# A change to a kernel

A Trainium2 kernel in raw Bass. Each change is traced through the code before it is run; then its result is given, and at the end why.

## The inputs

From the reference program:

~~~python
D_MODEL = 1024
BATCH = 1
SEQ = 512
DEPTH = 2
DEC_BATCH = 1
DEC_SEQ = 32
PAST_LEN = 256
CHUNK = 64
HEAD_DIM = 64
N_HEADS_A = 8
N_HEADS_B = 8
WIDTH_A = N_HEADS_A * HEAD_DIM
WIDTH_B = N_HEADS_B * HEAD_DIM
MIX_WIDTH = WIDTH_A + WIDTH_B
IDX_HEADS = 8
IDX_DIM = 64
TOPK_MAX = 256
Q_BLOCK = 128
N_BUCKETS = 32
T5_MAX_DISTANCE = 128
D_FF = 2816
CONV_WIDTH = 3
EPS = 1e-6
PROJ_SPLITS = (WIDTH_A, WIDTH_A, WIDTH_A, WIDTH_B, WIDTH_B, WIDTH_B, IDX_HEADS * IDX_DIM, IDX_DIM, IDX_HEADS)
PROJ_WIDTH = 3 * WIDTH_A + 3 * WIDTH_B + IDX_HEADS * IDX_DIM + IDX_DIM + IDX_HEADS
kernel_name = "hybrid_stickbreaking_dsa_convffn_step"
_drawn_inputs = setup_inputs
def setup_inputs(seed: int = 0) -> dict:
    key = jax.random.key(seed)
    ks = jax.random.split(key, 20)
    f32 = jnp.float32
    nrm = lambda k, shape, s=1.0: jax.random.normal(k, shape, f32) * s
    return {
        "x_prompt": nrm(ks[0], (BATCH, SEQ, D_MODEL)),
        "x_sample": nrm(ks[1], (DEC_BATCH, DEC_SEQ, D_MODEL)),
        "cache_a_k": nrm(ks[2], (DEPTH, DEC_BATCH, PAST_LEN, N_HEADS_A, HEAD_DIM)),
        "cache_a_v": nrm(ks[3], (DEPTH, DEC_BATCH, PAST_LEN, N_HEADS_A, HEAD_DIM)),
        "cache_b_k": nrm(ks[4], (DEPTH, DEC_BATCH, PAST_LEN, N_HEADS_B, HEAD_DIM)),
        "cache_b_v": nrm(ks[5], (DEPTH, DEC_BATCH, PAST_LEN, N_HEADS_B, HEAD_DIM)),
        "cache_idx_k": nrm(ks[6], (DEPTH, DEC_BATCH, PAST_LEN, IDX_DIM)),
        "state_ffn_conv": nrm(ks[7], (DEPTH, DEC_BATCH, CONV_WIDTH - 1, 2 * D_FF)),
        "rel_bias": nrm(ks[8], (N_BUCKETS, N_HEADS_B), 0.5),
        "norm1": 1.0 + nrm(ks[9], (DEPTH, D_MODEL), 0.01),
        "w_in": nrm(ks[10], (DEPTH, D_MODEL, PROJ_WIDTH), D_MODEL ** -0.5),
        "q_norm": 1.0 + nrm(ks[11], (DEPTH, HEAD_DIM), 0.01),
        "k_norm": 1.0 + nrm(ks[12], (DEPTH, HEAD_DIM), 0.01),
        "w_out": nrm(ks[13], (DEPTH, MIX_WIDTH, D_MODEL), MIX_WIDTH ** -0.5),
        "norm2": 1.0 + nrm(ks[14], (DEPTH, D_MODEL), 0.01),
        "w_up": nrm(ks[15], (DEPTH, D_MODEL, 2 * D_FF), D_MODEL ** -0.5),
        "conv_w": nrm(ks[16], (DEPTH, CONV_WIDTH, 2 * D_FF), CONV_WIDTH ** -0.5),
        "conv_b": nrm(ks[17], (DEPTH, 2 * D_FF), 0.01),
        "w_down": nrm(ks[18], (DEPTH, D_FF, D_MODEL), D_FF ** -0.5),
    }
def setup_inputs(seed=0):
    import zlib
    import numpy as np
    out = dict(_drawn_inputs(seed))
    spreads = {}
    factors = {'q_norm': 8.0, 'k_norm': 6.074, 'norm2': 3.924, 'conv_b': 4.445}
    for name, (base, spread) in spreads.items():
        noise = np.random.default_rng([zlib.crc32(name.encode()), seed]).standard_normal(out[name].shape)
        drawn = base * np.exp(spread * noise) if base else spread * noise
        out[name] = __import__('jax').numpy.asarray(drawn.astype(out[name].dtype))
    for name, factor in factors.items():
        out[name] = (out[name] * factor).astype(out[name].dtype)
    return out
~~~

## The kernel

This version passes the check below. Parts that the changes do not touch are left out, as marked.

~~~python
from contextlib import ExitStack
import math
import numpy as np
import concourse.bass as bass
from concourse import mybir
F32 = mybir.dt.float32
F32R = mybir.dt.float32r
BF16 = mybir.dt.bfloat16
ALU = mybir.AluOpType
ACT = mybir.ActivationFunctionType
P = 128
DM, SEQ, DEPTH, DEC, PAST = 1024, 512, 2, 32, 256
CHUNK, HD, NH, IDX_HEADS = 64, 64, 8, 8
DFF = 2816
EPS = 1e-6
N_BUCKETS, T5_MAX = 32, 128
TOK = SEQ + DEC
HALF = TOK // 2
KT = DM // P
PAIRS = NH // 2
QB = SEQ // P
KS = PAST + DEC
SKB = 3
TOPK_P = min(256, SEQ // 4)
TOPK_S = min(256, (PAST + DEC) // 4)
FT = DFF // P
PARTS = [8, 8, FT - 16]
UFT = 2 * FT
BIG = float(2.0 ** 100)
OUTSIDE = -3.0e38
TAKEN = -3.35e38
TAKEN_MAX = -3.2e38
EARLY = 3
AHEAD = KT - 2
X_CHUNKS = 4
LINE = 640
REL0 = 511
ZCAP = 40.0
COLS = [SEQ - c * P for c in range(QB)]
WOFF = [sum((b + 1) * P for b in range(c)) for c in range(QB + 1)]
def t5_bucket_of(rel):
    half, exact = N_BUCKETS // 2, N_BUCKETS // 4
    base = half if rel > 0 else 0
    n = abs(rel)
    if n < exact:
        return base + n
    large = exact + int(np.float32(np.log(np.float32(n / exact)) / np.float32(math.log(T5_MAX / exact)))
                        * np.float32(half - exact))
    return base + min(large, half - 1)
def constants():
    k, q = np.arange(P)[:, None], np.arange(P)[None, :]
    ident = (k == q)
    f = np.stack([ident, np.ones((P, P)), (k // HD == q // HD), (k + q == P - 1)]).astype(np.float32)
    neg = np.stack([-(k >= q).astype(np.float32), -np.ones((P, P))]).astype(np.float32)
    rep = (k % DEC == q % DEC) & (k < DEC)
    b = np.stack([ident, np.where(k >= q, -BIG, 0.0), rep]).astype(np.float32)
    hot = np.zeros((N_BUCKETS, LINE), np.float32)
    for r in range(LINE):
        hot[t5_bucket_of(r - REL0), r] = 1.0
    return f, neg, b, hot
class Events:
    def __init__(self, sem, keys, by=1):
        by_layer = keys if isinstance(keys, dict) else {l: keys for l in range(DEPTH)}
        self.sem = sem
        self.nth = {}
        for l in range(DEPTH):
            for k in by_layer[l]:
                assert (l, k) not in self.nth
                self.nth[(l, k)] = (len(self.nth) + 1) * by
        self.total = len(self.nth) * by
    def at(self, layer, key):
        return self.nth[(layer, key)]
    def last(self, layer, key):
        return self.nth[(layer - 1, key)]
def product(kind, i):
    return [("G", kind, i, 0), ("G", kind, i, 1)]
B_TILES = [(2 * p + e, b) for p in range(PAIRS) for b in range(QB) for e in range(2)] + [("s", 0), ("s", 1)]
def a_phase():
    fill = [("aq", 1), ("ak", 1), ("aq", 2), ("ak", 2), ("aq", 3), ("ak", 3), ("bv", 0), ("bv", 1), ("bv", 2)]
    halves = [half for u in fill for half in product(*u)]
    turn, leave = [("T", "av", PAIRS - 1), ("T", "ak", 0)], []
    def take():
        half = halves.pop(0)
        if half[3] == 1:
            leave.append(("E", *half[1:3]))
        return [half]
    def left():
        unit = leave.pop(0)
        if unit[1] in ("ak", "bv"):
            turn.append(("T", *unit[1:]))
        return [unit]
    def turned():
        return [turn.pop(0)] if turn else []
    s = []
    for h in range(NH - 2):
        s += [("AZ", h), ("AP", h)] + ([("AW", h // 2 - 1)] if h % 2 == 0 and h else []) + take() + take() + left() + [("TOPK", 1 + h % 2), ("AS", h)]
        s += (turned() if h % 2 == 0 else []) + [("AX", h)] + (turned() if h % 2 == 0 else [])
        s += take() + (left() if h % 2 else [])
        if h == NH - 3:
            s += turned()
    assert not halves and not leave
    bq, bk, bq1 = product("bq", 0), product("bk", 0), product("bq", 1)
    s += [("AZ", 6), ("AP", 6), ("AW", 2)] + turn + [bq[0], bq[1], ("E", "bq", 0), ("S", "bq", 0), ("AS", 6), ("AX", 6)]
    s += [("N", "bq", 0), ("Y", "bq", 0), bk[0], ("M", "bq", 0), ("W", "bq", 0), ("AZ", 7), ("AP", 7), bk[1], bq1[0]]
    s += [("E", "bk", 0), ("S", "bk", 0), ("TOPK", 1), ("AS", 7), ("AX", 7), ("N", "bk", 0), ("Y", "bk", 0), ("TOPK", 1)]
    s += [("ASZ",), ("AW", 3), bq1[1], ("ASP",), ("E", "bq", 1), ("ASS",), ("M", "bk", 0), ("W", "bk", 0), ("S", "bq", 1), product("bk", 1)[0], ("ASV",)]
    return s
def b_phase():
    n = len(B_TILES) // 2
    first, half, after = ({j: [] for j in range(n + 1)} for _ in range(3))
    for q in range(PAIRS - 1):
        p, j = q + 1, QB * q
        k = product("bk", p)
        first[j] += [("BR", j)]
        half[j] += (k[0:1] if q else []) + [("N", "bq", p), ("Y", "bq", p)]
        first[j + 1] += [("M", "bq", p), ("W", "bq", p), ("BR", j + 1)]
        half[j + 1] += [k[1], ("E", "bk", p)]
        after[j + 1] += [("S", "bk", p)]
        first[j + 2] += [("N", "bk", p), ("BR", j + 2), ("Y", "bk", p), ("M", "bk", p), ("W", "bk", p)]
        first[j + 3] += [("T", "bk", p - 1), ("BR", j + 3)]
        if p < PAIRS - 1:
            later = product("bq", p + 1)
            half[j + 2] += [later[0]]
            half[j + 3] += [later[1], ("E", "bq", p + 1)]
            after[j + 3] += [("S", "bq", p + 1)]
    last = QB * (PAIRS - 1)
    value = product("bv", PAIRS - 1)
    half[last - 2] += [value[0]]
    half[last] += [value[1], ("E", "bv", PAIRS - 1)]
    first[last + 1] += [("T", "bk", PAIRS - 1), ("T", "bv", PAIRS - 1)]
    half[last + 2] += [("G", "wo", 0, 0)]
    half[last + 4] += [("G", "wo", 1, 0)]
    for j in range(last, n):
        first[j] += [("BR", j)]
    for j in (0, 4, 4, 8, 8):
        first[j] += [("TOPK", 1)]
    for j in (3, 3, 7, 7):
        after[j] += [("TOPK", 1)]
    for p, j in enumerate((1, 1, 5, 9)):
        after[j] += [("QS", p)]
    for j in range(KT // 2):
        after[(9, 11, 11, 12)[j]] += [("O", j)]
    s = []
    for j in range(n + 1):
        if j < n:
            s += [("BL", j), ("BX", 2 * j), ("BX", 2 * j + 1)]
        s += first[j] + half[j]
        if j >= 2 and B_TILES[2 * j - 4][1] == QB - 1:
            s += [("BV", (j - 2) // QB)]
        if j:
            s += [("BT", 2 * j - 2), ("BT", 2 * j - 1)]
        s += after[j]
    s += [("BV", "s")]
    return s
def layer_steps(l):
    halves = product("ik", 0)
    norm = [("R", 1), ("Y", "R", 1), ("M", "R", 1), ("E", "ik", 0)]
    s = [("LK", "i"), halves[0], halves[1], ("LG",)]
    s += product("iq", 0) + norm if l == 0 else norm + product("iq", 0)
    s += [("E", "iq", 0)] + product("iq", 1) + [("E", "iq", 1), ("kci",), ("LK", "a"), ("T", "ik", 0), ("IDX", 0, 0)]
    for p, unit in enumerate((("iq", 2), ("iq", 3), ("av", 0))):
        halves = product(*unit)
        s += [halves[0], ("IDX", p, 1), halves[1], ("E", *unit), ("IDX", p + 1, 0)]
    halves = product("av", 1)
    s += [("kc", "a"), ("LK", "b"), halves[0], ("IDX", PAIRS - 1, 1), halves[1]]
    flips = [[("flip", i) for i in range(a, b)] if l == 0 else [] for a, b in ((0, 4), (4, 8), (8, 10))]
    s += [("T", "av", 0), ("E", "av", 1), ("TOPK", 1)] + flips[0]
    s += product("av", 2) + [("T", "av", 1), ("E", "av", 2), ("kc", "b"), ("LK", "p"), ("TOPK", 1)] + flips[1]
    s += product("aq", 0) + flips[2] + [("T", "av", 2), ("E", "aq", 0), ("TOPK", 1)] + product("ak", 0) + [("E", "ak", 0), ("TOPK", 1)]
    s += product("av", 3) + [("E", "av", 3), ("par",), ("TOPK", 1)]
    s += a_phase()
    s += b_phase()
    s += [("O", j) for j in range(KT // 2, KT)]
    s += [("G", "wo", 0, 1), ("E", "wo", 0), ("X", 2, 0), ("G", "wo", 1, 1), ("E", "wo", 1), ("X", 2, 1)]
    for m in range(2, KT):
        s += product("wo", m) + [("E", "wo", m), ("X", 2, m)]
    f = 0
    for part, n in enumerate(PARTS):
        for j in range(n):
            if f + j == 0:
                s += product("ua", 0) + [("R", 2), ("Y", "R", 2), ("M", "R", 2), ("E", "ua", 0)]
            elif j:
                s += product("ua", f + j) + [("E", "ua", f + j)]
            s += product("ug", f + j) + [("E", "ug", f + j)]
            if j < n - 1:
                s += [("F", f + j)]
        f += n
        last = part == len(PARTS) - 1
        if not last:
            s += product("ua", f) + [("F", f - 1), ("E", "ua", f)]
        else:
            s += [("F", f - 1)]
        down = [product("wd", part * KT + m) for m in range(KT)]
        if last:
            down[0:2] = [[down[0][0], down[1][0], down[0][1]], [down[1][1]]]
        for m in range(KT):
            s += down[m]
            if last and l == DEPTH - 1 and m:
                s += [("YT", m - 1)]
            s += [("E", "wd", part * KT + m)]
            if last and m < AHEAD:
                s += [("X", 1, m)] if l < DEPTH - 1 else []
            if last and m == 2:
                s += [("tail",)]
    return s
def schedule():
    bodies = [layer_steps(l) for l in range(DEPTH)]
    units = [st[1:3] for st in bodies[0] if st[0] == "G" and st[3] == 1]
    nu = len(units)
    out = [(0, ("L", 0)), (0, ("L", 1)), (0, ("strip",))]
    out += [(0, ("X", 1, j)) for j in range(2)] + [(0, ("C", 0))] + [(0, ("X", 1, j)) for j in range(2, KT)]
    out += [(0, ("L", 2)), (0, ("C", 1)), (0, ("L", 3))]
    n = 0
    for l, body in enumerate(bodies):
        if l:
            out += [(l, ("X", 1, j)) for j in range(AHEAD, KT)]
        for st in body:
# ... lines 218 to 227 left out
def ring_before(i, n, slots, total=None):
    if i >= slots:
        return True, i - slots
    return False, max(j for j in range(n) if j % slots == i % slots)
def trunk(nc, io, out):
    units, steps = schedule()
    NU = len(units)
    unit_no = {u: n for n, u in enumerate(units)}
    RAW, SPLIT = 2, 2
    def of_layers(wanted, name=lambda st: st):
        return {l: [name(st) for at, st in steps if at == l and wanted(st)] for l in range(DEPTH)}
# ... lines 239 to 259 left out
    with ctx:
        def sb(name, shape, dt=F32):
            return ctx.enter_context(nc.sbuf_tensor(name, shape, dt))
        def sem(name):
            return ctx.enter_context(nc.semaphore(name))
# ... lines 265 to 267 left out
        with ExitStack() as early:
            def eb(name, shape, dt=F32):
                return early.enter_context(nc.sbuf_tensor(name, shape, dt))
# ... lines 271 to 273 left out
        with ExitStack() as pro:
            x_nat = pro.enter_context(nc.sbuf_tensor("x_nat", [P, QB, DM], F32))
            xs_nat = pro.enter_context(nc.sbuf_tensor("xs_nat", [DEC, DM], F32))
        act_hi = sb("act_hi", [P, PARTS[0], TOK], F32R)
        act_lo = sb("act_lo", [P, PARTS[0], TOK], F32R)
        strip = sb("strip", [P, NH, SEQ])
        bias_s = sb("bias_s", [P, 2, KS])
# ... lines 281 to 287 left out
        q_smp = sb("q_smp", [P, PAIRS, 2, DEC])
        ks_t = {"a": sb("ksa_t", [P, PAIRS, KS]), "b": sb("ksb_t", [P, PAIRS, KS])}
        vs_nat = {"a": sb("vsa", [P, SKB, NH * HD]), "b": sb("vsb", [P, SKB, NH * HD])}
        cache = sb("cache", [P, 2, NH * HD])
        excl = sb("excl", [P, WOFF[QB]], BF16)
        excl_s = sb("excl_s", [DEC, KS], BF16)
        cf = sb("cf", [P, 4, P])
        cr = sb("cr", [P, 2, P], F32R)
        cb = sb("cb", [P, 3, P], BF16)
        ident, ones, head_ones, anti = (cf[:, i, :] for i in range(4))
        neg_tri_r, neg_ones_r = cr[:, 0, :], cr[:, 1, :]
        neg_tri, neg_ones = neg_tri_r.bitcast(F32), neg_ones_r.bitcast(F32)
        ident_b, causal_b, rep_b = (cb[:, i, :] for i in range(3))
        with ExitStack() as same:
            work = same.enter_context(nc.sbuf_tensor("work", [P, WOFF[QB]], F32))
        sp_lo = sb("sp_lo", [P, WOFF[QB]], F32R)
# ... lines 304 to 324 left out
        U = TOK + 4
# ... lines 326 to 330 left out
        g_ps = [ctx.enter_context(nc.psum_tensor(f"g_ps{i}", [P, 2, 512], F32)) for i in range(2)]
        a_pair = [ctx.enter_context(nc.psum_tensor(f"a_ps{i}", [P, 2, 512], F32)) for i in range(2)]
        a_ps = [a_pair[i // 2][:, i % 2, :] for i in range(4)]
        slots = g_ps + a_pair
        def gslot(l, key):
            return slots[slot_of[(l, key)]]
        line_dram = nc.dram_tensor("bias_line", (NH, LINE), F32, kind="Internal").ap()
        def ev(name, keys, by=1):
            return Events(sem(name), keys, by)
        def loaded_at(n):
            return 16 * (n // RAW + 1)
        loaded = [sem(f"loaded{i}") for i in range(RAW)]
        hi_done = sem("hi_done")
        lo_done = sem("lo_done")
# ... lines 345 to 368 left out
        IB = QB + 1
        itiles = [(p, b, e) for p in range(PAIRS) for b in range(1, IB) for e in range(2)]
        def score_of(b):
            if b == QB:
                return score[0:DEC, WOFF[QB] - P:]
            return score[:, WOFF[b] - P:WOFF[b + 1] - P]
        i_full = ev("i_full", itiles)
        i_relu = ev("i_relu", itiles)
# ... lines 377 to 408 left out
        tail_out = ev("tail_out", ["t"], 64)
        pro_in = sem("pro_in")
        pro_x = [sem(f"pro_x{i}") for i in range(X_CHUNKS)]
        pro_bias = sem("pro_bias")
        pro_line = sem("pro_line")
        pro_set = sem("pro_set")
        pro_turn = sem("pro_turn")
        pro_turned = sem("pro_turned")
        bias_tiles = [(strip[:, h, :], SEQ) for h in range(NH)] + [(bias_s[:, g, :], KS) for g in range(2)]
        pro_full = sem("pro_full")
        pro_free = sem("pro_free")
        y_nat = sem("y_nat")
        y_out = sem("y_out")
        y_rows = strip[:].rearrange("p a b -> p (a b)").rearrange("p (t d) -> p t d", t=QB)
        y_smp = prob[0:DEC].rearrange("p a b -> p (a b)")
        def gview(l, key, parts=P):
            return gslot(l, key)[0:parts, :, 0:HALF]
        def halves(ap):
            return ap.rearrange("p (a b) -> p a b", a=2)
        def unit_shape(n):
            kind, i = units[n]
            if kind == "ik":
                return KT, HD + IDX_HEADS
            if kind == "wd":
                return PARTS[i // KT], P
            return KT, P
        def unit_source(l, n):
            kind, i = units[n]
            if kind in ("wo",):
                src = io["w_out"][l][:, i * P:(i + 1) * P]
            elif kind == "ua":
                src = io["w_up"][l][:, i * P:(i + 1) * P]
            elif kind == "ug":
                src = io["w_up"][l][:, DFF + i * P:DFF + (i + 1) * P]
            elif kind == "wd":
                part, m = divmod(i, KT)
                r0 = sum(PARTS[:part]) * P
                src = io["w_down"][l][r0:r0 + PARTS[part] * P, m * P:(m + 1) * P]
            else:
                W = NH * HD
                at = {"aq": 0, "ak": W, "av": 2 * W, "bq": 3 * W, "bk": 4 * W, "bv": 5 * W, "iq": 6 * W, "ik": 7 * W}[kind]
                w = HD + IDX_HEADS if kind == "ik" else P
                src = io["w_in"][l][:, at + i * P:at + i * P + w]
            return src.rearrange("(k p) c -> p k c", p=P)
        q_use = [("iq", p) for p in range(PAIRS)] + [("aq", p) for p in range(PAIRS)] + [("bq", p) for p in range(PAIRS)]
        k_use = [("ik", 0)] + [("ak", p) for p in range(PAIRS)] + [("bk", p) for p in range(PAIRS)]
        def q_slot(kind, p):
            return q_use.index((kind, p)) % 2
        def k_slot(kind, p):
            return k_use.index((kind, p)) % 2
        def rows_source(kind, p):
            if kind in ("av", "bv"):
                return (nraw, vb)[p % 2][:]
            return k_t[:, k_slot(kind, p), :]
        def z_view(c):
            bank, off = [(0, 0), (1, 0), (2, 0), (1, COLS[1])][c]
            return a_ps[bank][:, off:off + COLS[c]]
        def w_view(t, c):
            off = [0, 512, 1024, 512 + COLS[1]][c]
            return t[:, off:off + COLS[c]]
        ZB = [(0, 512), (512, 512), (1024, 256)]
        SPLIT_W = [512, COLS[1], 256]
        sp_hi = act_hi[:, PAIRS:KT, :].rearrange("p a b -> p (a b)")
        def relu_of(i):
            return prob[:, i % 4, :]
        def a_wts(h, j):
            o, w = ZB[j]
            if h % 2 == 0:
                return wts[:, o:o + w]
            return prob[:, j, 0:w]
        def bt_bank(i):
            t = btiles[i]
            if t[0] != "s" and t[1] < 2:
                return a_ps[2][:, (i % 2) * 256:(i % 2) * 256 + 256]
            return a_ps[2 + i % 2]
        def pair_weights(w, e, c):
            if w == "b":
                return w_view((wts, work)[e], c)
            bank, off = [(0, 0), (1, 0), (2, 0), (1, COLS[1])][c]
            return a_wts(e, bank)[:, off:off + COLS[c]]
        def prob_f(j):
            return prob[:].rearrange("p a b -> p (a b)")[:, 0:TOK] if j % 2 == 0 else nraw[:]
        def norm_raw(kind):
            return nraw[:] if kind == "bq" else o_t[:, KT - 1, :]
        sq_keys = [st for l, st in steps if st[0] == "S" and l == 0]
        def sq_slot(key):
            return sq[:, sq_keys.index(key) % 2, :]
        def turn_ps(i):
            return a_ps[i % 4]
        def x_high(act, which, j):
            act.activation(prob_f(j), x_t[:, j, :], ACT.Copy, scale=gains[:, which - 1, j:j + 1])
            act.drain()
            act.activation(h_hi[:, j, :], prob_f(j), ACT.Copy).then_inc(xg_done.sem, 1)
        def squares(dve, j):
            part, total = sq[:, 0, :], sq[:, 1, :]
            if j == 0:
                dve.tensor_tensor(total, x_t[:, 0, :], x_t[:, 0, :], ALU.mult)
            else:
                dve.tensor_tensor(part, x_t[:, j, :], x_t[:, j, :], ALU.mult)
                dve.drain()
                dve.tensor_tensor(total, total, part, ALU.add)
            dve.drain()
            if j == KT - 1:
                dve.sem_inc(sqx_done.sem, 1)
        def x_low(pool, j):
            pool.tensor_tensor(h_lo[:, j, :], prob_f(j), h_hi[:, j, :].bitcast(F32), ALU.subtract).then_inc(x_split.sem, 1)
        def freed(eng, l, key):
            eng.sem_inc(g_free[slot_of[(l, key)]].sem, 1)
        row_keys = [k for l, k in rows_out.nth if l == 0]
        def prev_rows(eng, l, kind, p):
            i = row_keys.index((kind, p) if kind != "ik" else ("ik",))
            if i:
                eng.wait_ge(rows_out.sem, rows_out.at(l, row_keys[i - 1]))
            else:
                if l:
                    eng.wait_ge(tail_out.sem, tail_out.last(l, "t"))
        def idx_blocks(half):
            return (range(1, 3), range(3, IB))[half]
        def idx_shape(b):
            return (b * P, (b + 1) * P, P) if b < QB else (SEQ, KS, DEC)
        def b_width(t):
            return KS if t[0] == "s" else (t[1] + 1) * P
        o_keys = [k for l, k in o_full.nth if l == 0]
        def o_high(j):
            return act_lo[:, (j + KT // 2) % KT, :]
        def f_place(f):
            part = 0
            while f >= PARTS[part]:
                f -= PARTS[part]
                part += 1
            return part, f
        def v_product(pe, l, w, p):
            if w == "b" or p == 0:
                pe.wait_ge(t_done.sem, t_done.at(l, ("T", w + "v", p if w == "b" else PAIRS - 1)))
            key = o_keys[o_keys.index((w, p)) - 1]
            if o_keys.index((w, p)):
                pe.wait_ge(o_out.sem, o_out.at(l, key))
            for c in range(QB):
                for e in range(2):
                    d = slice(e * HD, (e + 1) * HD)
                    mm = pe.matmul(a_ps[3][d, c * P:SEQ], v_nat[:, c, p * P + e * HD:p * P + (e + 1) * HD], pair_weights(w, e, c),
                                   start=(c == 0), stop=(c == QB - 1), skip_group_check=True)
            mm.then_inc(o_full.sem, 1)
        def user_done(eng, l, kind, p):
            def w(e, key):
                eng.wait_ge(e.sem, e.at(l, key))
# ... lines 555 to 566 left out
        def q_free(eng, l, kind, p):
            same, m = ring_before(q_use.index((kind, p)), len(q_use), 2)
            if same or l:
                user_done(eng, l if same else l - 1, *q_use[m])
        def k_free(eng, l, kind, p):
            same, m = ring_before(k_use.index((kind, p)), len(k_use), 2)
            if same or l:
                user_done(eng, l if same else l - 1, *k_use[m])
# ... lines 575 to 597 left out
        def o_evac(dve, l, w, h):
            dve.wait_ge(o_full.sem, o_full.at(l, (w, h)))
            if (w, h) == ("a", 0):
                if l:
                    dve.wait_ge(g_full.sem, g_full.last(l, ("G", "wd", 3 * KT - 1)))
            t0 = 0 if w == "a" else PAIRS
            if h == "s":
                for e in range(2):
                    r = slice(e * HD, (e + 1) * HD)
                    src = a_ps[3][r, 0:PAIRS * 64].rearrange("p (t e q) -> p t e q", t=PAIRS, e=2)[:, :, e, :]
                    dve.tensor_copy(o_t[r, t0:t0 + PAIRS, SEQ:TOK], src)
            else:
                dve.tensor_copy(o_t[:, t0 + h, 0:SEQ], a_ps[3])
            dve.drain()
            dve.sem_inc(o_out.sem, 1)
        block = ctx.enter_context(nc.Block())
        @block.sync
        def _(sp):
            sp.dma_start(cf[:], io["c_f32"].rearrange("a p c -> p a c")).then_inc(pro_in, 16)
            sp.dma_start(cr_f32, io["c_neg"].rearrange("a p c -> p a c")).then_inc(pro_in, 16)
            sp.dma_start(cb_f32, io["c_mask"].rearrange("a p c -> p a c")).then_inc(pro_in, 16)
            hot = work[0:N_BUCKETS, 0:LINE]
            sp.dma_start(hot, io["hot"]).then_inc(pro_in, 16)
            sp.dma_start(wts[0:N_BUCKETS, 0:NH], io["rel_bias"]).then_inc(pro_in, 16)
            sp.dma_start(gains[:, 0, :], io["gain_0"]).then_inc(pro_in, 16)
            sp.dma_start(xs_nat[:], io["x_sample"][0]).then_inc(pro_in, 16)
# ... lines 624 to 626 left out
            for l, st in steps:
                k = st[0]
                if k == "L":
                    n = st[1]
                    if n >= RAW:
                        sp.wait_ge(lo_done, n - RAW + 1)
                    kt, c = unit_shape(n % NU)
                    sp.dma_start(raw[:, n % RAW, 0:kt, 0:c], unit_source(n // NU, n % NU)).then_inc(loaded[n % RAW], 16)
                elif k == "strip":
                    sp.wait_ge(pro_bias, 1)
                    sp.dma_start(line_dram, cache[0:NH, :, :].rearrange("p a b -> p (a b)")[:, 0:LINE]).then_inc(pro_line, 16)
                    sp.wait_ge(pro_line, 16)
                    t = line_dram
                    for h in range(NH):
                        src = bass.AP(t.tensor, h * LINE, [[1, P], [1, SEQ]])
                        sp.dma_start(strip[:, h, :], src).then_inc(pro_line, 16)
                        src = bass.AP(t.tensor, h * LINE + REL0 - PAST - (DEC - 1), [[1, DEC], [1, KS]])
                        g, r = divmod(h, 4)
                        sp.dma_start(bias_s[(3 - r) * DEC:(4 - r) * DEC, g, :], src).then_inc(pro_line, 16)
                elif k == "YT":
                    m = st[1]
                    cols = slice(m * P, (m + 1) * P)
                    sp.wait_ge(y_nat, m + 1)
                    sp.dma_start(out["y_p"].rearrange("(t p) d -> p t d", p=P)[:, :, cols], y_rows[:, :, cols]).then_inc(y_out, 16)
                    sp.dma_start(out["y_s"][:, cols], y_smp[:, cols]).then_inc(y_out, 16)
# ... lines 652 to 656 left out
                    sp.dma_start(qk_gain[:], io["qk_gain"][l]).then_inc(gains_in.sem, 16)
                elif k == "LK":
                    w = st[1]
                    if w == "i":
                        if l:
                            sp.wait_ge(g_full.sem, g_full.last(l, ("par",)))
                        src = io["cache_idx_k"][l][0].rearrange("(t p) d -> p t d", p=P)
                        for e in range(2):
                            sp.dma_start(cache[:, :, e * HD:(e + 1) * HD], src).then_inc(cache_in["i"].sem, 16)
                        continue
                    sp.wait_ge(g_full.sem, g_full.at(l, {"a": ("kci",), "b": ("kc", "a"), "p": ("kc", "b")}[w]))
                    if w == "p":
                        for i in range(3):
# ... lines 670 to 673 left out
                    src = io["cache_a_k" if w == "a" else "cache_b_k"][l][0].rearrange("(t p) h d -> p t (h d)", p=P)
                    sp.dma_start(cache[:], src).then_inc(cache_in[w].sem, 16)
                    if l:
                        sp.wait_ge(o_out.sem, o_out.last(l, (w, "s")))
                    src = io["cache_a_v" if w == "a" else "cache_b_v"][l][0].rearrange("(t p) h d -> p t (h d)", p=P)
                    sp.dma_start(vs_nat[w][:, 0:2, :], src).then_inc(vcache_in[w].sem, 16)
                elif k == "E" and st[1] == "ik":
                    sp.wait_ge(e_done.sem, e_done.at(l, st))
                    sp.dma_start(ik_t[HD:P, :], ik_t[0:HD, :]).then_inc(ikdup.sem, 16)
                    sp.dma_start(iks_t[HD:P, PAST:KS], ik_t[0:HD, SEQ:TOK]).then_inc(ikdup.sem, 16)
                elif k == "T":
                    sp.wait_ge(t_done.sem, t_done.at(l, st))
# ... lines 686 to 706 left out
        def _(act):
            act.wait_ge(pro_in, 112)
            act.wait_ge(pro_full, 1)
            act.activation(cache[0:NH, :, :].rearrange("p a b -> p (a b)")[:, 0:LINE].rearrange("p (a b) -> p a b", a=2),
                           g_ps[0][0:NH, :, 0:LINE // 2], ACT.Copy).then_inc(pro_bias, 1)
            act.wait_ge(pro_set, 1)
            act.preload_act_table_set("natural_log_exp_and_others")
            for l, st in steps:
                k = st[0]
                if k == "C":
# ... lines 717 to 719 left out
                    if n >= SPLIT:
                        before = n - SPLIT
                        act.wait_ge(g_full.sem, g_full.at(before // NU, ("G", *units[before % NU])))
                    act.activation(w_hi[:, n % SPLIT, 0:kt, 0:c], raw[:, n % RAW, 0:kt, 0:c], ACT.Copy).then_inc(hi_done, 1)
                elif k == "X":
                    _, which, j = st
# ... lines 726 to 741 left out
                    act.wait_ge(e_done.sem, e_done.at(l, ("E", st[1], st[2])))
# ... lines 743 to 751 left out
                        act.wait_ge(g_full.sem, g_full.at(l, ("T", "bv", 1)))
# ... lines 753 to 808 left out
                elif k == "AP":
                    h = st[1]
                    for j in (1, 2, 0):
                        o, w = ZB[j][0], SPLIT_W[j]
                        act.wait_ge(a_sp.sem, a_sp.at(l, (h, j)))
                        if h == 0 and j == 1:
                            if l:
                                act.wait_ge(g_full.sem, g_full.last(l, ("G", "wd", 3 * KT - 1)))
                        act.activation(sp_hi[:, o:o + w], work[:, o:o + w], ACT.Copy).then_inc(s_hi.sem, 1)
                elif k == "AX":
                    h = st[1]
# ... lines 820 to 834 left out
                elif k == "ASS":
                    act.wait_ge(as_full.sem, as_full.at(l, "s"))
                    act.wait_ge(o_full.sem, o_full.at(l, ("a", PAIRS - 1)))
                    act.activation(wts[:, 0:512], a_ps[0][:, 0:512], ACT.Exp)
                    act.activation(wts[0:DEC, 512:768], a_ps[1][0:DEC, 0:256], ACT.Exp).then_inc(a_w.sem, 1)
                elif k == "BX":
                    i = st[1]
# ... lines 842 to 845 left out
                elif k == "BT":
# ... lines 847 to 850 left out
                    if t[0] == "s":
                        act.activation(wts[:, t[1] * 384:t[1] * 384 + 256], src[:, 0:256], ACT.Copy)
                        act.activation(wts[0:DEC, t[1] * 384 + 256:t[1] * 384 + 384], src[0:DEC, 256:384], ACT.Copy).then_inc(bt_out.sem, 1)
                    else:
                        b = t[1]
# ... lines 856 to 862 left out
                elif k == "O":
# ... lines 864 to 867 left out
                    if j == PAIRS:
                        act.wait_ge(v_out.sem, v_out.at(l, "b"))
                    act.activation(o_high(j), o_t[:, j, :], ACT.Copy).then_inc(o_hi.sem, 1)
                elif k == "QS":
                    pair = st[1]
# ... lines 873 to 911 left out
                    act.wait_ge(rows_out.sem, rows_out.at(l, row_keys[-1]))
                    g = gslot(l, st)
                    ins = act.activation(tail_nat[:], g[0:UFT, 0, :].rearrange("p (a c) -> p a c", a=4), ACT.Copy)
                    act.drain()
                    freed(act, l, st)
                    act.sem_inc(tail_nat_done.sem, 1)
                elif k == "flip":
                    i = st[1]
                    b, w = bias_tiles[i]
                    act.wait_ge(pro_turn, i + 1)
                    act.activation(b, turn_ps(i)[:, 0:w], ACT.Copy).then_inc(pro_turned, 1)
                elif k == "YT":
                    m = st[1]
                    cols = slice(m * P, (m + 1) * P)
                    g = gslot(l, st)
                    act.wait_ge(g_full.sem, g_full.at(l, st))
                    act.activation(y_rows[:, :, cols], g[:, 0, :].rearrange("p (t c) -> p t c", t=QB), ACT.Copy)
# ... lines 929 to 933 left out
        def _(pe):
# ... lines 935 to 938 left out
            for j in range(KT):
# ... lines 940 to 944 left out
                for t in range(QB):
                    pe.transpose(g[:, 0, t * P:(t + 1) * P], x_nat[:, t, j * P:(j + 1) * P], ident)
                pe.transpose(g[:, 1, 0:DEC], xs_nat[:, j * P:(j + 1) * P], ident[0:DEC, 0:DEC]).then_inc(pro_full, 1)
            for l, st in steps:
                k = st[0]
# ... lines 950 to 1028 left out
                elif k == "T":
# ... lines 1030 to 1033 left out
                        pe.wait_ge(e_done.sem, e_done.at(l, ("E", kind, p)))
                    c = HD + IDX_HEADS if kind == "ik" else P
                    src = rows_source(kind, p)[0:c]
                    for t in range(QB):
                        pe.transpose(g[:, 0, t * P:t * P + c], src[:, t * P:(t + 1) * P], ident[0:c, 0:c])
                    pe.transpose(g[0:DEC, 1, 0:c], src[:, SEQ:TOK], ident[0:c, 0:c]).then_inc(g_full.sem, 1)
                elif k == "tail":
                    pe.wait_ge(a_hi.sem, a_hi.at(l, FT - 1))
# ... lines 1042 to 1044 left out
                elif k == "IDX":
                    p = st[1]
                    pe.wait_ge(e_done.sem, e_done.at(l, ("E", "iq", p)))
# ... lines 1048 to 1057 left out
                    for b in idx_blocks(st[2]):
                        q0, w, nq = idx_shape(b)
                        for e in range(2):
                            i = itiles.index((p, b, e))
                            r = slice(e * HD, (e + 1) * HD)
                            if i >= 4:
                                pe.wait_ge(i_relu.sem, i_relu.at(l, itiles[i - 4 + (1 - e)]))
                            keys = ik_t[r, 0:w] if b < QB else iks_t[r, 0:w]
                            pe.matmul(a_ps[i % 4][0:nq, 0:w], q_t[r, q_slot("iq", p), q0:q0 + nq], keys, start=True, stop=True).then_inc(i_full.sem, 1)
                elif k == "AZ":
                    h = st[1]
                    p, e = divmod(h, 2)
                    pe.wait_ge(e_done.sem, e_done.at(l, ("E", "ak", p)))
                    if h == 0:
                        pe.wait_ge(i_relu.sem, i_relu.at(l, itiles[-1]))
                        pe.wait_ge(pro_turned, len(bias_tiles))
                    else:
                        pe.wait_ge(a_w.sem, a_w.at(l, h - 1))
                    r = slice(e * HD, (e + 1) * HD)
                    ks, q = k_t[r, k_slot("ak", p), :], q_t[r, q_slot("aq", p), :]
                    for c in range(QB):
                        z = z_view(c)
# ... lines 1080 to 1100 left out
                            pe.wait_ge(s_lo0.sem, s_lo0.at(l, h))
                        z = z_view(c)
                        for d in range(c, QB - 1):
                            mask = neg_tri_r if d == c else neg_ones_r
                            mm = pe.matmul(z[:, (d - c) * P:], mask, w_view(sp_lo, d), start=False, stop=(c == 0 and d == QB - 2), skip_group_check=True)
                    mm.then_inc(as_full.sem, 1)
                elif k == "flip":
                    i = st[1]
                    b, w = bias_tiles[i]
                    if i == 0:
                        pe.wait_ge(pro_line, 16 * (2 * NH + 1))
                        pe.wait_ge(i_relu.sem, i_relu.at(l, itiles[-1]))
                    if i >= 4:
                        pe.wait_ge(pro_turned, i - 3)
                    pe.matmul(turn_ps(i)[:, 0:w], anti, b, start=True, stop=True).then_inc(pro_turn, 1)
                elif k == "YT":
                    m = st[1]
                    pe.wait_ge(x_new.sem, x_new.at(l, ("wd", 2 * KT + m)))
                    for t in range(QB):
                        pe.transpose(g[:, 0, t * P:(t + 1) * P], x_t[:, m, t * P:(t + 1) * P], ident)
                    pe.transpose(g[0:DEC, 1, 0:P], x_t[:, m, SEQ:TOK], ident).then_inc(g_full.sem, 1)
                elif k == "AW":
                    p = st[1]
                    pe.wait_ge(a_w.sem, a_w.at(l, 2 * p + 1))
                    v_product(pe, l, "a", p)
                elif k in ("ASZ", "ASS", "ASV"):
                    zs = [a_ps[0][:, 0:256], a_ps[0][:, 256:512], a_ps[1][0:DEC, 0:256]]
                    if k == "ASZ":
                        pe.wait_ge(a_w.sem, a_w.at(l, NH - 1))
                        pe.wait_ge(kc_done.sem, kc_done.at(l, "a"))
                        pe.wait_ge(vcache_in["a"].sem, vcache_in["a"].at(l, "v"))
# ... lines 1132 to 1139 left out
                    elif k == "ASS":
# ... lines 1141 to 1146 left out
                        pe.matmul(zs[1], neg_ones[0:DEC, :], sps[2], start=False, stop=True, skip_group_check=True)
                        pe.matmul(zs[2], neg_tri[0:DEC, 0:DEC], sps[2], start=False, stop=True, skip_group_check=True).then_inc(as_full.sem, 1)
                    else:
                        pe.wait_ge(a_w.sem, a_w.at(l, "s"))
# ... lines 1151 to 1157 left out
                elif k == "BL":
# ... lines 1159 to 1168 left out
                    if pair[0][0] == "s":
                        pe.wait_ge(kc_done.sem, kc_done.at(l, "b"))
                        pe.wait_ge(tk_done.sem, tk_done.at(l, "s"))
                        for half in range(2):
                            z = a_ps[half][:, 0:w]
                            for r in range(2):
                                p = 2 * half + r
                                pe.matmul(z[r * 64:(r + 1) * 64, :], q_smp[:, p, :, :], ks_t["b"][:, p, :], start=True, stop=False, skip_group_check=True)
                            pe.matmul(z, rep_b[0:DEC, :], excl_s[:], start=False, stop=True, skip_group_check=True).then_inc(bl_full.sem, 1)
                    else:
                        p = pair[0][0] // 2
# ... lines 1180 to 1184 left out
                        for e in range(2):
                            pe.matmul(a_ps[e][:, 0:w], ident_b, excl[:, WOFF[b]:WOFF[b] + w], start=False, stop=True).then_inc(bl_full.sem, 1)
                elif k == "BT":
                    i = st[1]
# ... lines 1189 to 1218 left out
        def _(dve):
# ... lines 1220 to 1230 left out
            for l, st in steps:
# ... lines 1232 to 1330 left out
                            dve.wait_ge(g_full.sem, g_full.at(l, ("T", kind, p - 2)))
# ... lines 1332 to 1334 left out
                            dve.wait_ge(g_full.sem, g_full.at(l, ("T", "av", PAIRS - 2 + p)))
# ... lines 1336 to 1348 left out
                            dve.wait_ge(g_full.sem, g_full.at(l, ("T", "bv", 2)))
                        else:
                            dve.wait_ge(sq_done.sem, sq_done.at(l, sq_keys[sq_keys.index(("S", kind, p)) - 1]))
# ... lines 1352 to 1391 left out
                elif k == "IDX":
                    for b in idx_blocks(st[2]):
                        for e in range(2):
# ... lines 1395 to 1397 left out
                            h = 2 * st[1] + e
                            dve.wait_ge(i_relu.sem, i_relu.at(l, key))
                            if h == 0 and b == 1:
                                dve.wait_ge(t_done.sem, t_done.at(l, ("T", "ik", 0)))
# ... lines 1402 to 1414 left out
                elif k == "AZ":
# ... lines 1416 to 1422 left out
                    for j in (1, 2, 0):
                        o, w = ZB[j]
                        dve.tensor_scalar(work[:, o:o + w], a_ps[j][:, 0:w], ZCAP, None, ALU.min).then_inc(a_min.sem, 1)
                elif k == "AP":
                    h = st[1]
                    for j in (1, 2, 0):
                        o, w = ZB[j]
                        dve.wait_ge(a_ln.sem, a_ln.at(l, (h, j)))
                        dve.tensor_tensor(work[:, o:o + w], work[:, o:o + w], a_ps[j][:, 0:w], ALU.max).then_inc(a_sp.sem, 1)
                    dve.wait_ge(s_hi.sem, s_hi.at(l, (h, 0)))
                    dve.tensor_tensor(sp_lo[:, 0:SPLIT_W[0]], work[:, 0:SPLIT_W[0]], sp_hi[:, 0:SPLIT_W[0]].bitcast(F32), ALU.subtract).then_inc(s_lo0.sem, 1)
                elif k == "ASZ":
                    dve.wait_ge(az_full.sem, az_full.at(l, "s"))
                    dve.wait_ge(as_full.sem, as_full.at(l, NH - 1))
                    views = ((P, 0, 512, a_ps[0]), (DEC, 512, 256, a_ps[1]))
                    for j, (r, o, w, z) in enumerate(views):
# ... lines 1439 to 1443 left out
                        dve.tensor_tensor(work[0:r, o:o + w], work[0:r, o:o + w], z[0:r, 0:w], ALU.max).then_inc(a_sp.sem, 1)
                elif k == "ASV":
                    o_evac(dve, l, "a", "s")
                elif k == "AW":
                    o_evac(dve, l, "a", st[1])
                elif k == "BL":
                    for i in (2 * st[1], 2 * st[1] + 1):
                        t = btiles[i]
                        w = b_width(t)
                        dve.wait_ge(bl_full.sem, bl_full.at(l, t))
                        if i >= 4:
                            dve.wait_ge(bt_full.sem, bt_full.at(l, btiles[i - 4]))
                        else:
# ... lines 1457 to 1498 left out
_OUT = [("y_p", (1, SEQ, DM)), ("y_s", (1, DEC, DM)),
# ... lines 1500 to 1505 left out
def kernel(**inputs):
# ... lines 1507 to 1518 left out
    for name, a in data.items():
        arrays["in_" + name] = a
        io[name] = nc.dram_tensor("in_" + name, a.shape, mybir.dt.from_np(a.dtype), kind="ExternalInput").ap()
    out = {}
    for name, shape in _OUT:
        ap = nc.dram_tensor("out_" + name, shape, F32, kind="ExternalOutput").ap()
# ... lines 1525 to 1535 left out
~~~

## The check

Each version is built for the chip and then run in the instruction-level simulator with its race detector on. The run must end, and the outputs must be finite and agree with the reference within bounds. A version can fail by a data race, a semaphore race, a deadlock, NaN or inf, wrong values, a read of memory that it has not written, or a refusal by the build. The simulator fills memory that was never written with NaN and refuses most reads of bytes that still belong to an earlier tile.

## Change 1, to the kernel above

~~~diff
--- before.py
+++ after.py
@@ -50,7 +50,7 @@
 def constants():
     k, q = np.arange(P)[:, None], np.arange(P)[None, :]
     ident = (k == q)
-    f = np.stack([ident, np.ones((P, P)), (k // HD == q // HD), (k + q == P - 1)]).astype(np.float32)
+    f = np.stack([ident, np.ones((P, P)), (k // HD == q // HD)]).astype(np.float32)
     neg = np.stack([-(k >= q).astype(np.float32), -np.ones((P, P))]).astype(np.float32)
     rep = (k % DEC == q % DEC) & (k < DEC)
     b = np.stack([ident, np.where(k >= q, -BIG, 0.0), rep]).astype(np.float32)
@@ -161,14 +161,18 @@
     for p, unit in enumerate((("iq", 2), ("iq", 3), ("av", 0))):
         halves = product(*unit)
         s += [halves[0], ("IDX", p, 1), halves[1], ("E", *unit), ("IDX", p + 1, 0)]
+        if l == 0:
+            s += [("tile", h) for h in ((0, 1, 2), (3, 4, 5), (6, 7))[p]]
     halves = product("av", 1)
     s += [("kc", "a"), ("LK", "b"), halves[0], ("IDX", PAIRS - 1, 1), halves[1]]
-    flips = [[("flip", i) for i in range(a, b)] if l == 0 else [] for a, b in ((0, 4), (4, 8), (8, 10))]
-    s += [("T", "av", 0), ("E", "av", 1), ("TOPK", 1)] + flips[0]
-    s += product("av", 2) + [("T", "av", 1), ("E", "av", 2), ("kc", "b"), ("LK", "p"), ("TOPK", 1)] + flips[1]
-    s += product("aq", 0) + flips[2] + [("T", "av", 2), ("E", "aq", 0), ("TOPK", 1)] + product("ak", 0) + [("E", "ak", 0), ("TOPK", 1)]
+    s += [("T", "av", 0), ("E", "av", 1), ("TOPK", 1)]
+    s += product("av", 2) + [("T", "av", 1), ("E", "av", 2), ("kc", "b"), ("LK", "p"), ("TOPK", 1)]
+    s += product("aq", 0) + [("T", "av", 2), ("E", "aq", 0), ("TOPK", 1)] + product("ak", 0) + [("E", "ak", 0), ("TOPK", 1)]
     s += product("av", 3) + [("E", "av", 3), ("par",), ("TOPK", 1)]
-    s += a_phase()
+    for st in a_phase():
+        s.append(st)
+        if l == 0 and st[0] == "AX" and st[1] < 4:
+            s += [("strip", 2 * st[1]), ("strip", 2 * st[1] + 1)]
     s += b_phase()
     s += [("O", j) for j in range(KT // 2, KT)]
     s += [("G", "wo", 0, 1), ("E", "wo", 0), ("X", 2, 0), ("G", "wo", 1, 1), ("E", "wo", 1), ("X", 2, 1)]
@@ -207,7 +211,7 @@
     bodies = [layer_steps(l) for l in range(DEPTH)]
     units = [st[1:3] for st in bodies[0] if st[0] == "G" and st[3] == 1]
     nu = len(units)
-    out = [(0, ("L", 0)), (0, ("L", 1)), (0, ("strip",))]
+    out = [(0, ("L", 0)), (0, ("L", 1)), (0, ("line",))]
     out += [(0, ("X", 1, j)) for j in range(2)] + [(0, ("C", 0))] + [(0, ("X", 1, j)) for j in range(2, KT)]
     out += [(0, ("L", 2)), (0, ("C", 1)), (0, ("L", 3))]
     n = 0
@@ -291,10 +295,10 @@
         cache = sb("cache", [P, 2, NH * HD])
         excl = sb("excl", [P, WOFF[QB]], BF16)
         excl_s = sb("excl_s", [DEC, KS], BF16)
-        cf = sb("cf", [P, 4, P])
+        cf = sb("cf", [P, 3, P])
         cr = sb("cr", [P, 2, P], F32R)
         cb = sb("cb", [P, 3, P], BF16)
-        ident, ones, head_ones, anti = (cf[:, i, :] for i in range(4))
+        ident, ones, head_ones = (cf[:, i, :] for i in range(3))
         neg_tri_r, neg_ones_r = cr[:, 0, :], cr[:, 1, :]
         neg_tri, neg_ones = neg_tri_r.bitcast(F32), neg_ones_r.bitcast(F32)
         ident_b, causal_b, rep_b = (cb[:, i, :] for i in range(3))
@@ -335,6 +339,7 @@
         def gslot(l, key):
             return slots[slot_of[(l, key)]]
         line_dram = nc.dram_tensor("bias_line", (NH, LINE), F32, kind="Internal").ap()
+        turns_dram = nc.dram_tensor("bias_turns", (NH, P, LINE), F32, kind="Internal").ap()
         def ev(name, keys, by=1):
             return Events(sem(name), keys, by)
         def loaded_at(n):
@@ -412,9 +417,8 @@
         pro_bias = sem("pro_bias")
         pro_line = sem("pro_line")
         pro_set = sem("pro_set")
-        pro_turn = sem("pro_turn")
-        pro_turned = sem("pro_turned")
-        bias_tiles = [(strip[:, h, :], SEQ) for h in range(NH)] + [(bias_s[:, g, :], KS) for g in range(2)]
+        pro_turns = sem("pro_turns")
+        pro_strip = sem("pro_strip")
         pro_full = sem("pro_full")
         pro_free = sem("pro_free")
         y_nat = sem("y_nat")
@@ -493,8 +497,6 @@
         sq_keys = [st for l, st in steps if st[0] == "S" and l == 0]
         def sq_slot(key):
             return sq[:, sq_keys.index(key) % 2, :]
-        def turn_ps(i):
-            return a_ps[i % 4]
         def x_high(act, which, j):
             act.activation(prob_f(j), x_t[:, j, :], ACT.Copy, scale=gains[:, which - 1, j:j + 1])
             act.drain()
@@ -632,17 +634,22 @@
                         sp.wait_ge(lo_done, n - RAW + 1)
                     kt, c = unit_shape(n % NU)
                     sp.dma_start(raw[:, n % RAW, 0:kt, 0:c], unit_source(n // NU, n % NU)).then_inc(loaded[n % RAW], 16)
-                elif k == "strip":
+                elif k == "line":
                     sp.wait_ge(pro_bias, 1)
                     sp.dma_start(line_dram, cache[0:NH, :, :].rearrange("p a b -> p (a b)")[:, 0:LINE]).then_inc(pro_line, 16)
+                elif k == "tile":
+                    h = st[1]
                     sp.wait_ge(pro_line, 16)
-                    t = line_dram
-                    for h in range(NH):
-                        src = bass.AP(t.tensor, h * LINE, [[1, P], [1, SEQ]])
-                        sp.dma_start(strip[:, h, :], src).then_inc(pro_line, 16)
-                        src = bass.AP(t.tensor, h * LINE + REL0 - PAST - (DEC - 1), [[1, DEC], [1, KS]])
-                        g, r = divmod(h, 4)
-                        sp.dma_start(bias_s[(3 - r) * DEC:(4 - r) * DEC, g, :], src).then_inc(pro_line, 16)
+                    src = bass.AP(line_dram.tensor, h * LINE, [[0, P], [1, LINE]])
+                    sp.dma_start(turns_dram[h], src).then_inc(pro_turns, 16)
+                elif k == "strip":
+                    h = st[1]
+                    sp.wait_ge(pro_turns, 16 * NH)
+                    src = bass.AP(turns_dram.tensor, h * P * LINE + P - 1, [[LINE - 1, P], [1, SEQ]])
+                    sp.dma_start(strip[:, h, :], src).then_inc(pro_strip, 16)
+                    g, r = divmod(h, 4)
+                    src = bass.AP(turns_dram.tensor, h * P * LINE + REL0 - PAST, [[LINE - 1, DEC], [1, KS]])
+                    sp.dma_start(bias_s[r * DEC:(r + 1) * DEC, g, :], src).then_inc(pro_strip, 16)
                 elif k == "YT":
                     m = st[1]
                     cols = slice(m * P, (m + 1) * P)
@@ -660,6 +667,8 @@
                     if w == "i":
                         if l:
                             sp.wait_ge(g_full.sem, g_full.last(l, ("par",)))
+                        else:
+                            sp.wait_ge(pro_line, 16)
                         src = io["cache_idx_k"][l][0].rearrange("(t p) d -> p t d", p=P)
                         for e in range(2):
                             sp.dma_start(cache[:, :, e * HD:(e + 1) * HD], src).then_inc(cache_in["i"].sem, 16)
@@ -915,11 +924,6 @@
                     act.drain()
                     freed(act, l, st)
                     act.sem_inc(tail_nat_done.sem, 1)
-                elif k == "flip":
-                    i = st[1]
-                    b, w = bias_tiles[i]
-                    act.wait_ge(pro_turn, i + 1)
-                    act.activation(b, turn_ps(i)[:, 0:w], ACT.Copy).then_inc(pro_turned, 1)
                 elif k == "YT":
                     m = st[1]
                     cols = slice(m * P, (m + 1) * P)
@@ -1070,7 +1074,6 @@
                     pe.wait_ge(e_done.sem, e_done.at(l, ("E", "ak", p)))
                     if h == 0:
                         pe.wait_ge(i_relu.sem, i_relu.at(l, itiles[-1]))
-                        pe.wait_ge(pro_turned, len(bias_tiles))
                     else:
                         pe.wait_ge(a_w.sem, a_w.at(l, h - 1))
                     r = slice(e * HD, (e + 1) * HD)
@@ -1104,15 +1107,6 @@
                             mask = neg_tri_r if d == c else neg_ones_r
                             mm = pe.matmul(z[:, (d - c) * P:], mask, w_view(sp_lo, d), start=False, stop=(c == 0 and d == QB - 2), skip_group_check=True)
                     mm.then_inc(as_full.sem, 1)
-                elif k == "flip":
-                    i = st[1]
-                    b, w = bias_tiles[i]
-                    if i == 0:
-                        pe.wait_ge(pro_line, 16 * (2 * NH + 1))
-                        pe.wait_ge(i_relu.sem, i_relu.at(l, itiles[-1]))
-                    if i >= 4:
-                        pe.wait_ge(pro_turned, i - 3)
-                    pe.matmul(turn_ps(i)[:, 0:w], anti, b, start=True, stop=True).then_inc(pro_turn, 1)
                 elif k == "YT":
                     m = st[1]
                     pe.wait_ge(x_new.sem, x_new.at(l, ("wd", 2 * KT + m)))
@@ -1447,6 +1441,8 @@
                 elif k == "AW":
                     o_evac(dve, l, "a", st[1])
                 elif k == "BL":
+                    if l == 0 and st[1] == 0:
+                        dve.wait_ge(pro_strip, 32 * NH)
                     for i in (2 * st[1], 2 * st[1] + 1):
                         t = btiles[i]
                         w = b_width(t)
~~~

### Trace

1. The hunks, in order.
   - `constants()`: drops the fourth plane of `f`.
   - `layer_steps`: adds `("tile", h)` after the IDX trips p = 0, 1, 2 of layer 0, removes the `flip` steps, and adds `("strip", h)` pairs after `AX` 0..3 of layer 0.
   - `schedule`: the opening `("strip",)` becomes `("line",)`.
   - `cf`: 4 planes to 3, `anti` gone.
   - New DRAM tensor `turns_dram` (8, 128, 640) F32.
   - `pro_turn`/`pro_turned` become `pro_turns`/`pro_strip`; `bias_tiles` and `turn_ps` go.
   - sync: `line`, `tile` and `strip` branches, plus a `pro_line` wait in `LK` "i" of layer 0.
   - ACT and PE: the `flip` branches go, and so does the `pro_turned` wait in `AZ` 0.
   - DVE: `BL` 0 of layer 0 waits `pro_strip` for `32 * NH`.

2. Constants. `cf` is filled by `sp.dma_start(cf[:], io["c_f32"].rearrange(...))`. The destination is now [128, 3, 128]. The input is declared in `kernel` with `a.shape`, so it is 3 planes if `data` holds `f`; the line that fills `data` is left out. The DMA count stays 7, so `act.wait_ge(pro_in, 112)` still matches. The only printed reader of `anti` was the removed PE `flip` matmul. SBUF shrinks by 512 bytes per partition, so no space sum is needed.

3. Do the `strip` values come out the same? Formerly the load put line[h, p + c] in row p, and the `anti` matmul then put row 127 - m in row m, giving line[h, 127 - m + c]. Now `tile` writes `turns_dram[h]` from `[[0, P], [1, LINE]]`, so each of the 128 rows is the whole line. `strip` reads offset `h*P*LINE + P - 1` with steps `[LINE - 1, P], [1, SEQ]`. Element (p, c) lies at 127 + 639p + c = 640p + (127 - p + c), which is row p, column 127 - p + c.
   - p = 0: columns 127..638.
   - p = 64: columns 63..574.
   - p = 127: columns 0..511.
   
   All lie below 640, and the last offset is 127 + 81153 + 511 = 81791, below 81920. The value is line[127 - p + c], as before.

4. Do the `bias_s` values match? Formerly head r of group g went to rows (3 - r)·32 + d with line[511 - 256 - 31 + d + c]. After reversal, row 32r + j takes d = 31 - j, hence line[255 - j + c]. Now rows `r * DEC:(r + 1) * DEC` read from 255 + 639j + c, which is row j, column 255 - j + c. Columns run from 224 (j = 31, c = 0) to 542 (j = 0, c = 287). The changed row block `(3 - r)` to `r` is exactly what the lost reversal requires. For h = 5, divmod gives g = 1, r = 1, rows 32..63. Eight heads fill all 128 rows of both groups.

5. Operands. The `tile` copies are DRAM to DRAM on sync with a repeated source. The Trainium skill on DMA allows a source to repeat (a broadcast) and forbids only repeated destinations; `turns_dram[h]` names each element once. The outer dim is 128 on both sides and rows are contiguous, so descriptor counts are small. The `strip` loads have contiguous 2048-byte rows and the `bias_s` loads contiguous 1152-byte rows; no later dim steps partitions.

6. Counts. `pro_line` now has one producer, 16. Tiles are (0,1,2), (3,4,5), (6,7), eight in all, so `pro_turns` ends at 128 = `16 * NH`. Pairs after `AX` 0..3 give heads 0..7, two DMAs each: 16 × 16 = 256 = `32 * NH`. Can a wait be met by the wrong DMA among several in flight? Both waits ask for the full total, so every producer must have finished.

7. DRAM order. `line` writes `line_dram`; each `tile` first does `sp.wait_ge(pro_line, 16)`. Each `strip` first does `sp.wait_ge(pro_turns, 16 * NH)`. Queue order is not relied on, and every byte read was written.

8. Does `cache` get overwritten while the `line` DMA still reads it? The old step waited for `pro_line` at once; `line` itself no longer does. The next printed writer of `cache` is `LK` "i", on the same engine, and its new layer-0 branch does `sp.wait_ge(pro_line, 16)` before either load. Writers "a" and "b" come later on that engine. The source is written by ACT before `pro_bias`, which `line` waits for.

9. Removed waits: PSUM. Flips used `a_ps[i % 4]` between the last IDX and `AZ` 0. `AZ` 0 keeps `pe.wait_ge(i_relu.sem, i_relu.at(l, itiles[-1]))`, which orders it behind the last ACT read of the IDX tiles. With the flips gone there is no other printed writer there. Layer 1 never had flips, so the shorter path was already the one taken with `pro_turned` long satisfied. The slot assignment lies in left-out lines.

10. Who reads `strip` and `bias_s`, and when? The removed `AZ` wait was the old gate for everything. The consumer must be in phase B: `BL` on DVE runs after `bl_full` and guards buffers with `bt_full`, and the PE work printed for `BL` adds only `excl` and no bias. The exact reading lines are in 1457 to 1498, left out. DVE's wait stands before the loop over tiles 0 and 1, so all later DVE reads, layer 1 included, follow it. GpSimd cannot take these logits from PSUM. Could ACT's `BX` read the bias itself? Its left-out lines cannot be checked, though it consumes what `BL` makes.

11. Late writes. Could `strip` DMAs land on another use of those bytes? `strip` was live from the prologue through layer 1, so it shares nothing used between. `x_nat` may lie at reused addresses, but its readers are prologue transposes, and the writes now come later than before. The final reuse, `y_rows`, is written by ACT at `YT` of layer 1, after phase B, which follows DVE's `pro_strip` wait.

12. Deadlock? Sync meets `line`, then `LK` "i", tiles, then strips, each waiting only on its own earlier DMAs. Strips stand before all of `b_phase` in the step list, so DVE's wait at `BL` 0 needs nothing after it. Sync's other printed waits in between (`lo_done`, `g_full`, `t_done`) belong to earlier steps and need no `BL`. The names `tile`, `line` and `strip` match no other printed branch; `"T"` is compared by equality.

13. Forecast. Values, bounds, counts and order all close. The riskiest access is the delayed write of `strip`/`bias_s` against its phase B reader, closed by `dve.wait_ge(pro_strip, 32 * NH)`. The remaining doubt is an unseen reader outside DVE, or an unseen use of a removed name. The version is expected to pass.

Verdict before the run: it passes the check (chance of passing: 88 in 100).

### Result

The version passed the check. It also gave the right result on a Trainium2 chip.

## Why change 1 passed

A near version failed with a data race:

~~~text
RaceCondition: Single-core race (core 0)
WRITE(cache) without proper synchronization with prior op READ(cache) that updates pro_line to 16, but this WRITE only waited on pro_line >= 0. Both are SDMA packets (numbered per (queue, engine) ring, over the whole run, in the order their producers registered them): prior is packets on HWDGE queue of SP (qSPDynamicHW) engines 0,1,2,3,4,5,6,7 (#13 on engine 0); current is packets on HWDGE queue of SP (qSPDynamicHW) engines 0,1,2,3,4,5,6,7,8,9,10,11,12,13,14,15 (#16 on engine 0): the two DMAs spray these bytes over their engines differently (or the simulator does not know which engine moves wh [cut]
[cut]
~~~

From that version to this one:

~~~diff
--- before.py
+++ after.py
@@ -668,4 +668,6 @@
                         if l:
                             sp.wait_ge(g_full.sem, g_full.last(l, ("par",)))
+                        else:
+                            sp.wait_ge(pro_line, 16)
                         src = io["cache_idx_k"][l][0].rearrange("(t p) d -> p t d", p=P)
                         for e in range(2):
~~~

The easiest place to break was `cache`. The old `strip` step waited `pro_line` right after issuing the line copy. The new `line` step only issues it, reading `cache[0:NH, :, :]`, and the next printed `sp.wait_ge(pro_line, 16)` outside `LK` stands in `tile`, after the first IDX trips. `LK` "i" comes earlier and overwrites `cache`. In layer 0 its only guard is the added `else:` branch, `sp.wait_ge(pro_line, 16)`.

The near version lacks just those two lines, and its message names that pair: WRITE(cache) against the READ(cache) that takes `pro_line` to 16, while the write waited only on `pro_line >= 0`. The read runs on engines 0 to 7, the write on 0 to 15. The Trainium skill's DMA page says nothing orders DMAs across engines and that the completion semaphore is the available ordering there; issuing both from SP is not enough when their packets run on different engines. The message applies that rule.

The values hold because the skewed read replaces `anti`: strip row p gets line[127 - p + c], and bias row 32r + j gets line[255 - j + c], as before. The full totals, 128 on `pro_turns` and 256 on `pro_strip`, guard the reads of `turns_dram` and DVE's reads of `strip` and `bias_s`.

The trace in hindsight. Step 8 decided it: it found the `cache` overwrite and the branch that closes it, exactly what the near run shows.

Step 12 is false in "each waiting only on its own earlier DMAs": `line` waits `pro_bias`, which ACT increments. No cycle follows, since ACT raises it before its step loop. Its list of sync's other waits also omits `e_done`, which the `E` "ik" step waits on before the first `tile`; that step too stands before all of `b_phase`. The counts 112, 128 and 256, the offsets 81791 and 224 to 542, and the row lengths all recompute.

Steps 9, 10 and 11 rested partly on left-out lines: slot assignment, the actual reader of `strip` and `bias_s`, and the address sharing. Step 2 also left open how `data` is filled. The pass shows no race or wrong value from these in the simulator; the separate chip run also gave the right result.

To carry over. When a change moves a completion wait away from the DMA that reads a buffer, find the next writer of that buffer and check that it is ordered after that completion, even if the same queue issues both, unless on every shared byte the write's packet follows the read's in the same ring.
